# A change to a kernel

A Trainium2 kernel in raw Bass. Each change is traced through the code before it is run; then its result is given, and at the end why.

## The inputs

From the reference program:

~~~python
D_MODEL = 1024
BATCH = 1
SEQ = 512
DEPTH = 1
MLA_HEADS = 8
MLA_NOPE = 64
MLA_ROPE = 32
MLA_V = 64
MLA_Q_LORA = 512
MLA_KV_LORA = 256
DIL_HEADS = 8
DIL_HEAD_DIM = 64
DIL_PATTERNS = ((128, 1), (512, 4), (2048, 16))
DIL_WIDTH = DIL_HEADS * DIL_HEAD_DIM
MIX_WIDTH = MLA_HEADS * MLA_V + DIL_WIDTH
IN_COLS = MLA_Q_LORA + MLA_KV_LORA + MLA_ROPE + 3 * DIL_WIDTH
SPLITS = (MLA_Q_LORA,
          MLA_Q_LORA + MLA_KV_LORA,
          MLA_Q_LORA + MLA_KV_LORA + MLA_ROPE,
          MLA_Q_LORA + MLA_KV_LORA + MLA_ROPE + DIL_WIDTH,
          MLA_Q_LORA + MLA_KV_LORA + MLA_ROPE + 2 * DIL_WIDTH)
D_FF = 2816
CONV_WIDTH = 3
ROPE_THETA = 10000.0
EPS = 1e-6
Q_BLOCK = 128
NEG_INF = -1e30
DEPTH_2 = 2
MIX_WIDTH_2 = D_MODEL
DA_WIDTH = MIX_WIDTH_2 // 2
SC_WIDTH = MIX_WIDTH_2 // 4
LRU_WIDTH = MIX_WIDTH_2 - DA_WIDTH - SC_WIDTH
DA_HEAD_DIM = 64
DA_HEADS = DA_WIDTH // (2 * DA_HEAD_DIM)
NUM_BUCKETS = 32
MAX_DISTANCE = 128
SUBLN_EPS = 1e-5
SC_KERNEL = 3
def setup_inputs(seed=0):
    out = dict(first_inputs(seed))
    for name, value in second_inputs(seed + 1).items():
        if name != "x":
            out[name + "_2"] = value
    return out
def setup_inputs(seed=0):
    import zlib
    import numpy as np
    out = dict(_drawn_inputs(seed))
    spreads = {}
    factors = {'g_mix_norm': 5.883,
     'g_q_lat': 8.0,
     'g_kv_lat': 3.434,
     'g_mla_q_nope': 8.0,
     'g_mla_q_pe': 8.0,
     'g_mla_k_nope': 8.0,
     'g_mla_k_pe': 8.0,
     'g_dil_q': 8.0,
     'g_dil_k': 8.0,
     'b_conv': 4.054,
     'ffn1_norm_2': 4.244,
     'lam_k1_2': 5.199,
     'lam_k2_2': 8.0,
     'subln_gain_2': 20.081,
     'lru_conv_b_2': 113.392,
     'lru_ba_2': 200.0,
     'lru_bx_2': 200.0,
     'ffn2_norm_2': 6.284,
     'final_norm_2': 20.871,
     'lru_wa_2': 28.008,
     'lru_lambda_2': 25.312,
     'lru_conv_w_2': 8.0,
     'lru_wx_2': 8.0}
    for name, (base, spread) in spreads.items():
        noise = np.random.default_rng([zlib.crc32(name.encode()), seed]).standard_normal(out[name].shape)
        drawn = base * np.exp(spread * noise) if base else spread * noise
        out[name] = __import__('jax').numpy.asarray(drawn.astype(out[name].dtype))
    for name, factor in factors.items():
        out[name] = (out[name] * factor).astype(out[name].dtype)
    return out
~~~

## The kernel

This version passes the check below. Parts that the changes do not touch are left out, as marked.

~~~python
from contextlib import ExitStack
import math
import numpy as np
import concourse.bass as bass
from concourse import mybir
from concourse.alu_op_type import AluOpType as ALU
ACT = mybir.ActivationFunctionType
F32 = mybir.dt.float32
F32R = mybir.dt.float32r
I32 = mybir.dt.int32
P = 128
S = 512
D = 1024
DT = D // P
# ... lines 15 to 17 left out
UB = 16
LAYERS = 2
# ... lines 20 to 22 left out
ADA_EARLY = 8
U_ADA = 24
# ... lines 25 to 28 left out
def ffn_units(f):
# ... lines 30 to 32 left out
    return names + [("down" + f, 3 * c + part) for c in range(4) for part in range(3)]
# ... lines 34 to 41 left out
UNITS = split_units()
UNIT = {name: n for n, name in enumerate(UNITS)}
N_QB, N_KVB, N_WO = UNIT["qb", 0], UNIT["kvb", 0], UNIT["wo", 0]
# ... lines 45 to 51 stand in the diff
        out.append(name)
        out += [("ada", a) for a in ADA_AFTER.get(name, ())]
    return out
STREAM = stream_order()
AT = {name: v for v, name in enumerate(STREAM)}
U_PAD = 0
def stored_order():
    out = [("ada", a) for a in range(ADA_EARLY, U_ADA)]
# ... lines 60 to 69 left out
    at, n = {}, 0
# ... lines 71 to 73 left out
        at[name] = n
# ... lines 75 to 77 left out
    at, n = {}, 0
# ... lines 79 to 81 left out
        at[name] = n
        n += w
    return at, n
COL, NCOL = column_plan()
LCOL, NLCOL = layer_plan()
CONST = {name: n * P for n, name in enumerate(("ident", "ones", "perm64", "permq"))}
QAT = {3: (0, 0, 0), 2: (1, 0, 512), 0: (1, 384, 896), 1: (2, 0, 1024)}
# ... lines 89 to 100 left out
LOG_EXP = "natural_log_exp_and_others"
SUB_EPS = 1e-5
class Signals:
# ... lines 104 to 106 left out
    def inc(self, kind, *step, by=1):
        if kind not in self.sems:
            self.sems[kind] = self.ctx.enter_context(self.nc.semaphore("s_" + kind))
        self.count[kind] = self.count.get(kind, 0) + by
        if self.built:
            assert self.value[step] == (kind, self.count[kind]), (kind, step)
        else:
            assert step not in self.value, step
            self.value[step] = (kind, self.count[kind])
        return self.sems[kind], by
    def land(self, kind, *step):
        return self.inc(kind, *step, by=16)
    def at(self, *step):
        if not self.built:
            return None, 0
        kind, v = self.value[step]
        return self.sems[kind], v
# ... lines 124 to 128 left out
def build(nc, wstream, ada_in, x_in, pos_in, cols_in, layer_in, const_in, strip_in, bucket_in, rel_in, lru_in, y_out):
    scratch = nc.dram_tensor("bias_by_distance", (8, 640), F32, kind="Internal").ap()
    strips_dram = nc.dram_tensor("bias_strips", (8, P, S), F32, kind="Internal").ap()
    with ExitStack() as ctx:
        sig = Signals(nc, ctx)
        inc, land, at = sig.inc, sig.land, sig.at
# ... lines 135 to 141 left out
        raw = [place(f"raw{s}", [P, UB, P]) for s in range(2)]
# ... lines 143 to 145 left out
        ahi = place("ahi", [P, DT, S], F32R)
        alo = place("alo", [P, DT, S], F32R)
# ... lines 148 to 150 left out
        def region(name, tile, shape, dt=F32):
            return place(name, shape, dt, big + int(tile * TILE))
        const = place("const", [P, len(CONST) * P])
        cols = place("cols", [P, NCOL])
        lc = [place(f"lc{l}", [P, NLCOL]) for l in range(LAYERS)]
        bd = [place(f"bd{l}", [P, 4, P]) for l in range(LAYERS)]
        mod = place("mod", [P, 48])
        gcol = place("gcol", [P, 16])
        small = place("small", [P, 16])
# ... lines 160 to 163 left out
        lsmall = [place(f"lsmall{l}", [P, 32]) for l in range(LAYERS)]
        sq = [place(f"sq{s}", [P, S]) for s in range(2)]
        tmp = [place(f"tmp{s}", [P, S]) for s in range(4)]
        rstd = place("rstd", [P, S])
# ... lines 168 to 173 stand in the diff
        qn, qp, kn = region("qn", 17, [P, 4, S]), region("qp", 21, [P, 2, S]), region("kn", 4, [P, 4, S])
        qt, kt_ = region("qt", 9, [P, 8, S]), region("kt", 17, [P, 8, S])
        mla_out = [(region(f"mla_hi{i}", 9 + 2 * i, [P, S], F32R), region(f"mla_lo{i}", 10 + 2 * i, [P, S], F32R)) for i in range(4)]
        vt, zv = region("vt", 25, [P, 4, S]), region("zv", 17, [P, 4, S])
        sin_dil, cos_dq, cos_dk = (region(name, 29 + n, [P, S]) for n, name in enumerate(("sin_dil", "cos_dq", "cos_dk")))
        strip_row = region("strip_row", 32, [P, S])
        kv_hi, kv_lo = region("kv_hi", 33, [P, 2, S], F32R), region("kv_lo", 35, [P, 2, S], F32R)
        angles = [region("angle_dil", 34, [P, S]), region("angle_mla", 35, [P, S])]
        pos_i, rel = region("pos_i", 36, [1, S], I32), region("rel", 33, [32, 8])
        sin_mla, cos_q, cos_k = (region(name, 37 + n, [P, S]) for n, name in enumerate(("sin_mla", "cos_q", "cos_k")))
        onehot, dist = region("onehot", 38, [32, 2 * 640]), region("dist", 25, [8, 640])
        E = [region(f"E{s}", 33 + 2.5 * s, [P, PACKED]) for s in range(2)]
# ... lines 186 to 213 left out
        vtok2 = region("vtok2", 34.5, [P, 4, P])
        strip2 = [[region(f"strip{h}{m}", 35.5 + 2 * h + m, [P, S]) for m in range(2)] for h in range(2)]
        otok = tmp[0]
        W = [region(f"W{n}", 39.5 + n, [P, S]) for n in range(4)] + [tmp[3]]
        def C(name, w=P):
            return const[:, CONST[name]:CONST[name] + w]
        def col(name, j=0):
            return cols[:, COL[name] + j:COL[name] + j + 1]
        def lcol(l, name, j=0):
            return lc[l][:, LCOL[name] + j:LCOL[name] + j + 1]
        def bank(b, m=P, n=S, lo=0):
            return ps[lo:lo + m, b, 0:n]
# ... lines 226 to 231 stand in the diff
            if f == "c":
                return col("ffn1_0", j)
            return lcol(int(f[1]), "mix" if f[0] == "1" else "next", j)
# ... lines 235 to 267 left out
        def pe_program(pe):
            def mm3(out, s, b, m, rhi, rlo, start, stop, home=None):
                wh, wl = (w[:, b, 0:m] for w in home or (whi[s], wlo[s]))
                pe.matmul(out, wh, rhi, start=start, stop=False)
                pe.matmul(out, wl, rhi, start=False, stop=False)
                return pe.matmul(out, wh, rlo, start=False, stop=stop)
            def unit(u, banks, inputs, parts, order=range(DT), width=P):
                pe.wait_ge(*at("lo", u))
                for kt in order:
                    if inputs:
                        pe.wait_ge(*at(*inputs(kt)))
                    for m in range(2):
                        hi, lo = parts(kt)
                        ins = mm3(bank(banks[m]), u % 2, kt * 2 + m, P, hi, lo, kt == order[0], kt == order[-1], (hi_of(u), lo_of(u)))
                ins.then_inc(*inc("unit", "unit", u))
            def a_parts(kt):
                return ahi[:, kt, :], alo[:, kt, :]
            def total(b, key):
                pe.matmul(bank(b), C("ones"), rstd[:], start=True, stop=True).then_inc(*inc("total", "total", key))
            def total_last(key, last):
                pe.wait_ge(*at("added", key, DT - 2))
                pe.wait_ge(*at(last, 3))
# ... lines 290 to 302 stand in the diff
                for m in range(2):
                    for e in range(2):
                        ins = pe.matmul(ps[:, b, lo + m:lo + m + 1], part[:, e, P * m:P * (m + 1)], C("ones")[:, 0:1],
# ... lines 306 to 332 stand in the diff
                    ins = pe.matmul(ps[0:17, 3, :], sel[:, SEL_LQ:SEL_LQ + 17], sq[j % 2][:], start=(j == 0), stop=False)
# ... lines 334 to 345 stand in the diff
            unit(2, (0, 1), None, a_parts)
            for j in range(2, 4):
                lat_sum("q", j)
            def kv_weights(kt, e, at_, m):
                return tuple(by_heads(w[N_KVB % 2])[:, kt, e, at_:at_ + m] for w in (whi, wlo))
            def product(t):
                b = projected_bank(t)
                if t == "pe":
                    u, m = UNIT["z", 18], 96
                    blocks = [(whi[u % 2][:, 2 * kt, 0:m], wlo[u % 2][:, 2 * kt, 0:m], ahi[:, kt, :], alo[:, kt, :]) for kt in range(DT)]
# ... lines 356 to 379 left out
                ins.then_inc(*(inc("unit", "unit", u) if t in UNIT_ENDS else inc("tile_mm", "tile_mm", t)))
# ... lines 381 to 399 left out
            def turn(t):
                tile, rows, by, _, _ = source(t)
# ... lines 402 to 430 left out
            def head_scores(h, *free):
# ... lines 432 to 443 left out
                for i in Q_ORDER:
                    b, off, _ = QAT[i]
# ... lines 446 to 500 left out
                    ins.then_inc(*(inc("unit", "unit", u) if m else inc("tile_mm", "z_mm", j)))
# ... lines 502 to 580 left out
                    ins.then_inc(*(inc("unit", "unit", u) if c % 4 == 3 else inc("tile_mm", "wo_part", c)))
# ... lines 582 to 589 left out
                    ins.then_inc(*(inc("unit", "unit", u) if c % 4 == 3 else inc("tile_mm", "wo_rest", c)))
# ... lines 591 to 652 left out
                                ins.then_inc(*(inc("unit", "unit", u) if m else inc("tile_mm", "end_mm")))
# ... lines 654 to 752 left out
                    ins.then_inc(*(inc("unit", "unit", u) if c % 4 == 3 else inc("tile_mm", "out_part", l, c)))
# ... lines 754 to 765 left out
                        ins.then_inc(*(inc("unit", "unit", u) if c % 4 == 3 else inc("tile_mm", "out_rest", l, c)))
# ... lines 767 to 842 left out
        def act_program(act):
            def split(u):
                act.wait_ge(*at("raw", AT[UNITS[u]]))
                if u == N_UP:
                    act.wait_ge(*at("mix", HEADS - 1))
                elif u >= 2:
# ... lines 849 to 861 stand in the diff
                for m in range(2 if gain else 0):
                    j = j0 + m
                    act.wait_ge(*at(name, j))
                    if gain:
                        if j == 0 and banks_done:
                            act.wait_ge(*at(*banks_done))
                        act.activation(ahi[:, j, :], x[:, j, :], ACT.Copy, scale=gain(j)).then_inc(*inc("a_hi", "a_hi", sum_key, j))
                for m in range(2):
# ... lines 870 to 872 left out
                    act.activation(sq[m][:], x[:, j, :], ACT.Square).then_inc(*inc("x_sq", "x_sq", sum_key, j))
            def modulated(key, g, sh):
                for j in range(DT):
                    act.wait_ge(*at("scaled", key, j))
                    act.activation(ahi[:, j, :], tmp[j % 4][:], ACT.Identity, bias=mod[:, sh + j:sh + j + 1])\
                        .then_inc(*inc("a_hi", "a_hi", key, j))
            act.dma_start(cols[:], cols_in).then_inc(*land("d_cols", "cols"))
# ... lines 880 to 912 stand in the diff
                act.activation(a[:, 8:10], lc[l][:, LCOL["lambda"]:LCOL["lambda"] + 2], ACT.Abs).then_inc(*inc("decay_act", "decay_abs", l))
                act.wait_ge(*at("decay_abs", l))
# ... lines 915 to 930 stand in the diff
                act.activation(hi[:, j, :], bank(b), ACT.Copy, scale=col(gain, j)).then_inc(*inc("lat_hi", "lat_hi", kind, j))
                if j >= 2 or kind == "kv":
                    act.wait_ge(*at("lat_sum", "q", j - 2 if kind == "q" else j + 2))
                act.activation(sq[j % 2][:], bank(b), ACT.Square).then_inc(*inc("lat_sq", "lat_sq", kind, j))
# ... lines 935 to 937 left out
            for n, (cos, sin) in enumerate(((cos_dq, sin_dil), (cos_q, sin_mla))):
                act.wait_ge(*at("angle_ok", n))
                act.activation(sin[:], angles[n][:], ACT.Sin)
                act.activation(tmp[n][:], angles[n][:], ACT.Abs).then_inc(*inc("angle_abs", "angle_abs", n))
                act.wait_ge(*at("angle_abs", n))
                act.activation(cos[:], tmp[n][:], ACT.Sin, bias=HALF_PI, scale=-1.0).then_inc(*inc("table", "table", n))
# ... lines 944 to 946 left out
            def split_queries(g):
                u = N_QB + g
                act.wait_ge(*at("raw", AT["qb", g]))
                act.wait_ge(*at("unit", u - 2))
                for n, (a, b, lo, w) in enumerate(QUERY_PARTS):
                    act.activation(by_tile(whi[u % 2])[:, :, a:b].rearrange("p k (h d) -> p k h d", h=4),
                                   of_queries(raw[AT["qb", g] % 2], lo, w), ACT.Copy).then_inc(*inc("hi", *(("hi", u) if n else ("hi_q", u))))
# ... lines 954 to 957 left out
            def squares(t, rows, b):
# ... lines 959 to 963 left out
                act.activation(sq[n % 2][0:rows, :], bank(b, rows), ACT.Square).then_inc(*inc("tile", "tile", t))
            def projected(t):
                b = projected_bank(t)
                act.wait_ge(*(at("unit", UNIT_ENDS[t]) if t in UNIT_ENDS else at("tile_mm", t)))
                if t[0] == "v":
                    act.activation(vt[:, t[1], :], bank(b), ACT.Copy).then_inc(*inc("tile", "tile", t))
                else:
                    tile, rows, _, _, _ = source(t)
                    act.activation(tile, bank(b, rows), ACT.Copy)
                    squares(t, rows, b)
            def z_out(j, b):
                u = UNIT["z", 6 + j - j % 2]
                act.wait_ge(*(at("unit", u) if j % 2 else at("z_mm", j)))
# ... lines 977 to 979 left out
                else:
                    act.activation(zv[:, j - 8, :], bank(b), ACT.Copy).then_inc(*inc("tile", "tile", ("z", j)))
            def head_seed(kind, b, n, out, bias):
                act.wait_ge(*at("stat", {"q": ("qp", 1), "kv": ("kn", 3), "z": ("z", 7)}[kind]))
                act.activation(out[0:n, :], ps[0:n, b, :], ACT.Ln, bias=bias).then_inc(*inc("head_seed", "head_log", kind))
                act.wait_ge(*at("head_log", kind))
                act.activation(out[0:n, :], out[0:n, :], ACT.Exp, scale=-0.5).then_inc(*inc("head_seed", "head_seed", kind))
            def split_kv():
                act.wait_ge(*at("raw", AT["kvb", 0]))
                act.wait_ge(*at("unit", N_KVB - 2))
                for kt in range(2):
                    for e in range(2):
                        act.activation(by_heads(whi[N_KVB % 2])[:, kt, e, :].rearrange("p (h d) -> p h d", h=8),
                                       of_heads(raw[AT["kvb", 0] % 2])[:, kt, :, e, :], ACT.Copy).then_inc(*inc("hi", *(("hi", N_KVB) if kt and e else ("hi_kv", kt, e))))
# ... lines 994 to 1251 left out
            root(6, "end")
        def dve_program(dve):
            def split(u):
                dve.wait_ge(*at("hi", u))
                r = AT[UNITS[u]] % 2
                dve.tensor_tensor(lo_of(u)[:], raw[r][:], hi_of(u)[:].bitcast(F32), ALU.subtract).then_inc(*inc("lo_dve", "lo", u))
# ... lines 1258 to 1264 stand in the diff
                dve.tensor_tensor(sq[1][:], rstd[:], rstd[:], ALU.mult).then_inc(*inc("rstd", "seed_2", key))
                dve.wait_ge(*at("seed_2", key))
                dve.scalar_tensor_tensor(sq[1][:], bank(6), -0.5 / D, sq[1][:], ALU.mult, ALU.mult).then_inc(*inc("rstd", "seed_m", key))
                dve.wait_ge(*at("seed_m", key))
                dve.scalar_tensor_tensor(rstd[:], sq[1][:], 1.5, rstd[:], ALU.add, ALU.mult).then_inc(*inc("rstd", "rstd", key))
            def clear(key):
                dve.memset(rstd[:], D * 1e-6 / P).then_inc(*inc("clear", "clear", key))
            def add_square(key, j):
                dve.wait_ge(*at("x_sq", key, j))
                dve.wait_ge(*(at("added", key, j - 1) if j else at("clear", key)))
                dve.tensor_tensor(rstd[:], rstd[:], sq[j % 2][:], ALU.add).then_inc(*inc("added", "added", key, j))
            def residual(step, name, scale, gain, sum_key, j0):
                dve.wait_ge(*at(*step))
                if sum_key == "end" and j0 == DT - 2:
                    j = DT - 2
                    dve.scalar_tensor_tensor(x[:, j, :], bank(2), scale(j), x[:, j, :], ALU.mult, ALU.add).then_inc(*inc("x", name, j))
                    add_square("end", j)
                    dve.wait_ge(*at("unit", len(UNITS) - 1))
# ... lines 1283 to 1288 left out
                if gain:
                    for m in range(2):
                        j = j0 + m
                        dve.wait_ge(*at("a_hi", sum_key, j))
# ... lines 1293 to 1296 left out
            def modulated(key, root_key, n_gain, g, sh):
                dve.wait_ge(*at("rstd", root_key))
                dve.wait_ge(*at("gain", n_gain))
                for j in range(DT + 1):
                    if j < DT:
                        if j >= 4:
                            dve.wait_ge(*at("a", key, j - 4))
                        dve.scalar_tensor_tensor(tmp[j % 4][:], x[:, j, :], gcol[:, g + j:g + j + 1], rstd[:], ALU.mult, ALU.mult)\
                            .then_inc(*inc("scaled", "scaled", key, j))
                    if j > 0:
                        n = j - 1
                        dve.wait_ge(*at("a_hi", key, n))
                        dve.scalar_tensor_tensor(alo[:, n, :], tmp[n % 4][:], mod[:, sh + n:sh + n + 1], ahi[:, n, :].bitcast(F32),
                                                 ALU.add, ALU.subtract).then_inc(*inc("a", "a", key, n))
            def scaled_gain(n, g, c):
                dve.tensor_scalar(gcol[:, 8 * n:8 * n + 8], mod[:, c:c + 8], 1.0, None, ALU.add).then_inc(*inc("gain", "gain_1", n))
                dve.wait_ge(*at("gain_1", n))
                dve.tensor_tensor(gcol[:, 8 * n:8 * n + 8], gcol[:, 8 * n:8 * n + 8], cols[:, COL[g]:COL[g] + 8], ALU.mult)\
                    .then_inc(*inc("gain", "gain", n))
# ... lines 1316 to 1328 stand in the diff
                    else:
                        dve.wait_ge(*at("ada_part", a, kt - 2))
                        dve.scalar_tensor_tensor(y, w, c, y, ALU.mult, ALU.add).then_inc(*inc("ada_part", "ada_part", a, kt))
            def ada_out(a, b, lo):
                dve.wait_ge(*at("ada_mm", a))
                dve.tensor_tensor(mod[:, 2 * a:2 * a + 2], ps[:, b, lo:lo + 2], cols[:, COL["b_ada"] + 2 * a:COL["b_ada"] + 2 * a + 2], ALU.add)\
# ... lines 1335 to 1368 stand in the diff
            dve.scalar_tensor_tensor(dist[:, 512:640], ps[0:8, 1, 0:128], 8.0, onehot[0:8, 1152:1280], ALU.mult, ALU.add)\
                .then_inc(*inc("dist", "dist"))
            def latent(kind, j, b, hi, lo, gain):
                dve.wait_ge(*at("lat_sq", kind, j))
                dve.scalar_tensor_tensor(lo[:, j, :], bank(b), col(gain, j), hi[:, j, :].bitcast(F32), ALU.mult, ALU.subtract)\
                    .then_inc(*inc("lat_lo", "lat_lo", kind, j))
            def angle(n):
                a, m = angles[n][:], tmp[2 + n][:]
                dve.wait_ge(*at("angle", n))
                dve.wait_ge(*at("a", "first", DT - 1))
                dve.tensor_scalar(m, a, 1.0 / TWO_PI, MAGIC, ALU.mult, ALU.add).then_inc(*inc("angle", "turns_m", n))
                dve.wait_ge(*at("turns_m", n))
                dve.tensor_scalar(m, m, -MAGIC, None, ALU.add).then_inc(*inc("angle", "turns", n))
                dve.wait_ge(*at("turns", n))
                for i, c in enumerate((C1, C2, C3)):
                    dve.scalar_tensor_tensor(a, m, -c, a, ALU.mult, ALU.add).then_inc(*inc("angle", "reduced", n, i))
                    dve.wait_ge(*at("reduced", n, i))
                dve.tensor_scalar(a, a, 3.1415925, -3.1415925, ALU.min, ALU.max).then_inc(*inc("angle", "angle_ok", n))
# ... lines 1387 to 1409 left out
            for l in range(LAYERS):
                a = lsmall[l]
                dve.wait_ge(*at("decay_1", l))
                dve.tensor_scalar(a[:, 14:16], a[:, 10:12], -1.0, None, ALU.add).then_inc(*inc("decay", "decay_d", l))
# ... lines 1414 to 1416 left out
                dve.tensor_tensor(a[:, 14:16], a[:, 14:16], a[:, 16:18], ALU.add).then_inc(*inc("decay", "decay_n", l))
                dve.wait_ge(*at("decay_n", l))
                dve.reciprocal(a[:, 14:16], a[:, 14:16]).then_inc(*inc("decay", "decay_r", l))
                dve.wait_ge(*at("decay_ln", l))
                dve.tensor_tensor(a[:, 12:14], a[:, 12:14], a[:, 16:18], ALU.add).then_inc(*inc("decay", "decay_t0", l))
# ... lines 1422 to 1427 left out
                dve.tensor_tensor(a[:, 12:14], a[:, 12:14], a[:, 18:20], ALU.subtract).then_inc(*inc("decay", "decay_t3", l))
# ... lines 1429 to 1436 left out
            def sine(t):
                _, rows, _, _, sin = source(t)
# ... lines 1439 to 1451 left out
            def head(t, b):
                dve.wait_ge(*at("scale", t))
                tile, rows, _, _, _ = source(t)
# ... lines 1455 to 1872 left out
            root("end")
            dve.wait_ge(*at("rstd", "end"))
            for j in range(DT):
                dve.wait_ge(*at("x_sq", "end", j))
                dve.scalar_tensor_tensor(x[:, j, :], x[:, j, :], col("final", j), rstd[:], ALU.mult, ALU.mult).then_inc(*inc("y", "y", j))
# ... lines 1878 to 1883 stand in the diff
            pool.memset(own[:], 1.0).then_inc(*inc("constants", "own_clear"))
            pool.wait_ge(*at("own_clear"))
            pool.memset(sel[:, SEL_LQ:SEL_LQ + 16], 1e-6 / 512)
# ... lines 1887 to 1895 left out
            pool.wait_ge(*at("sel"))
            pool.wait_ge(*at("const"))
            pool.tensor_tensor(own[0:10, 3:4], C("ident")[0:10, 8:9], C("ident")[0:10, 9:10], ALU.add).then_inc(*inc("constants", "own_a"))
# ... lines 1899 to 1904 stand in the diff
            pool.dma_start(strips_dram, bass.AP(tensor=scratch.tensor, offset=P - 1, ap=[[640, 8], [-1, P], [1, S]]))\
                .then_inc(*land("d_strips", "strips"))
            def rotate(t):
                tile, rows, _, cos, _ = source(t)
                n = TURNED.index(t)
                pool.wait_ge(*at("turned_t", t))
                pool.wait_ge(*at("cosines", 0 if t[0] == "z" else 1))
                pool.tensor_tensor(tile, tile, cos[0:rows, :], ALU.mult).then_inc(*inc("rotated", "cos_t", t))
# ... lines 1913 to 1919 stand in the diff
            for t in ("pe", ("qp", 0), ("qp", 1)):
                rotate(t)
            pool.wait_ge(*at("head", ("qp", 1)))
            pool.dma_start(kt_[64:96, :, :], kpe[64:96, :].unsqueeze(1).broadcast_to([32, 8, S])).then_inc(*land("d_kpe", "k_pe"))
# ... lines 1924 to 1926 left out
            pool.dma_start(strip_row[:], strip_in[1]).then_inc(*land("d_dil", "strip", 1))
            def strip(l, h, m):
                pool.wait_ge(*at("strips"))
                pool.dma_start(strip2[h % 2][m][:], strips_dram[2 * h + m]).then_inc(*land(f"d_strip{h % 2}{m}", "strip2", l, h, m))
            def feed_forward(f):
                if f == "c":
                    return
                for i in range(HALF):
                    for m in range(2):
                        pool.wait_ge(*at("silu", f, i, m))
                        pool.tensor_tensor(tmp[m][:], tmp[m][:], rstd[:], ALU.mult).then_inc(*inc("silu_r", "silu_r", f, i, m))
# ... lines 1938 to 1963 left out
        def sp_program(sp):
            def load(v):
                name, slot, sem = STREAM[v], raw[v % 2], f"ld{v % 2}"
                if v >= 2:
                    gone = STREAM[v - 2]
                    sp.wait_ge(*(at("ada_part", gone[1], DT - 1) if gone[0] == "ada" else at("lo", UNIT[gone])))
                if name[0] == "wo" or name[0][:4] == "wout":
                    pair, half = name[1] % 2, name[1] // 2 if name[0] == "wo" else 1 - name[1] // 2
                    for n in range(2):
                        sp.dma_start(slot[:, 8 * n:8 * n + 8, :], wstream[STORED["w_o" + name[0][2:], 2 * pair + n]][:, 8 * half:8 * half + 8, :])\
# ... lines 1974 to 1981 stand in the diff
                load(v)
            for j, n in ((0, 2), (2, 2), (4, 2), (6, 1), (7, 1)):
                sp.wait_ge(*at("y", j + n - 1))
                sp.dma_start(y_out[:, j:j + n, :], x[:, j:j + n, :]).then_inc(*land(f"d_side{j}", "out", j))
            for j in (0, 2, 4, 6, 7):
                sp.wait_ge(*at("out", j))
        programs = ((sp_program, nc.sync), (act_program, nc.scalar), (pe_program, nc.tensor), (dve_program, nc.vector),
                    (pool_program, nc.gpsimd))
        for program, _ in programs:
# ... lines 1991 to 1993 left out
        for program, engine in programs:
# ... lines 1995 to 2003 left out
def wide_order(n, first=0):
# ... lines 2005 to 2008 left out
        for part in range(3):
# ... lines 2010 to 2022 left out
    for kt in range(DT):
# ... lines 2024 to 2049 left out
def columns_of(plan, n, vectors):
    out = np.zeros((P, n), np.float32)
    for name, a in vectors.items():
        a = np.asarray(a).reshape(-1)
        w = -(-a.size // P)
        full = np.zeros(w * P, a.dtype)
# ... lines 2056 to 2058 left out
def constants():
    ident = np.eye(P)
    ones = np.ones((P, P))
# ... lines 2062 to 2089 left out
def kernel(**inputs):
# ... lines 2091 to 2097 left out
    cols = columns_of(COL, NCOL, {
# ... lines 2099 to 2143 left out
~~~

## The check

Each version is built for the chip and then run in the instruction-level simulator with its race detector on. The run must end, and the outputs must be finite and agree with the reference within bounds. A version can fail by a data race, a semaphore race, a deadlock, NaN or inf, wrong values, a read of memory that it has not written, or a refusal by the build. The simulator fills memory that was never written with NaN and refuses most reads of bytes that still belong to an earlier tile.

## Change 1, to the kernel above

~~~diff
--- before.py
+++ after.py
@@ -45,7 +45,8 @@
 N_GATE, N_UP = UNIT["gatec", 0], UNIT["upc", 0]
 ADA_AFTER = {("qb", 0): (8,), ("qb", 1): (9,), ("kvb", 0): (10,), ("z", 6): (11,), ("z", 8): (12, 13),
              ("z", 10): (14, 15), ("z", 12): (16, 17), ("z", 14): (18, 19)} | {("upc", 2 * n + 2): (20 + n,) for n in range(4)}
-BY_DVE = (1, 3, 5, 6, 7) + tuple(range(ADA_EARLY, U_ADA))
+BY_DVE = tuple(range(ADA_EARLY, U_ADA))
+EARLY = (0, 4, 1, 5, 2, 6, 3, 7)
 def stream_order():
     out = []
     for name in UNITS:
@@ -168,6 +169,8 @@
         stat = [place(f"stat{s}", [P, 16]) for s in range(4)]
         ps = ctx.enter_context(nc.psum_tensor("ps", [P, 8, S], F32))
         early = region("early", 0, [P, ADA_EARLY, UB, P])
+        c32 = region("c32", 33.25, [P, DT, 32])
+        part = [region(f"part{i}", 42 + 0.5 * i, [P, 2 * P]) for i in range(2)]
         lat_hi, lat_lo = region("lat_hi", 0, [P, 4, S], F32R), region("lat_lo", 4, [P, 4, S], F32R)
         zq, zk = region("zq", 0, [P, 4, S]), region("zk", 4, [P, 4, S])
         kpe = region("kpe", 8, [P, S])
@@ -226,6 +229,7 @@
         EPS, HALF_PI = small[:, 0:1], small[:, 2:3]
         ONE = small[:, 3:4]
         SILU_C = small[:, 8:16]
+        ONE_32ND = small[:, 4:5]
         def ffn_scale(f, j):
             return mod[:, 40 + j:41 + j] if f == "c" else 0.5
         def ffn_gain(f, j):
@@ -290,13 +294,34 @@
                 pe.matmul(bank(6), C("ones"), rstd[:], start=True, stop=False)
                 pe.wait_ge(*at("x_sq", key, DT - 1))
                 pe.matmul(bank(6), C("ones"), sq[1][:], start=False, stop=True).then_inc(*inc("total", "total", key))
+            def ada_rows(a):
+                k = EARLY.index(a)
+                pe.wait_ge(*at("early", a))
+                if k:
+                    pe.wait_ge(*at("ada_copy", EARLY[k - 1]))
+                for kt in range(DT):
+                    g = 32 * (kt % 4)
+                    ins = pe.matmul(ps[g:g + 32, 0, 0:2 * P], c32[:, kt, :], early[:, a, 2 * kt:2 * kt + 2, :].rearrange("p b n -> p (b n)"),
+                                    start=(kt < 4), stop=(kt >= 4))
+                ins.then_inc(*inc("ada_rows", "ada_rows", a))
             def ada_columns(a):
-                pe.wait_ge(*at("early", a))
+                k = EARLY.index(a)
+                pe.wait_ge(*at("ada_copy", a))
+                if k:
+                    pe.wait_ge(*at("mod", EARLY[k - 1]))
                 for m in range(2):
-                    for kt in range(DT):
-                        ins = pe.matmul(ps[:, 7, 2 * a + m:2 * a + m + 1], early[:, a, kt * 2 + m, :], SILU_C[:, kt:kt + 1],
-                                        start=(kt == 0), stop=(kt == DT - 1))
+                    ins = pe.matmul(ps[:, 2, 2 * a + m:2 * a + m + 1], part[k % 2][:, P * m:P * m + P], ONE_32ND, start=True, stop=True)
                 ins.then_inc(*inc("ada_mm", "ada_mm", a))
+            def x_sum(j):
+                pe.wait_ge(*at("x_sq", "x", j))
+                pe.matmul(bank(3), C("ones"), sq[j % 2][:], start=(j == 0), stop=(j == DT - 1))\
+                    .then_inc(*(inc("x_sum", "x_sum", j) if j < DT - 1 else inc("total", "total", "x")))
+            def first(kts):
+                for kt in kts:
+                    pe.wait_ge(*at("a", "first", kt))
+                    for m in range(2):
+                        ins = mm3(bank(4 + m), 0, kt * 2 + m, P, ahi[:, kt, :], alo[:, kt, :], kt == 0, kt == DT - 1)
+                return ins
             def ada_sums(a, b, lo):
                 pe.wait_ge(*at("ada_part", a, DT - 1))
                 part = acc(a)[:].rearrange("p (e n) -> p e n", e=2)
@@ -306,27 +331,52 @@
                                         start=(e == 0), stop=(e == 1))
                 ins.then_inc(*inc("ada_mm", "ada_mm", a))
             pe.wait_ge(*at("silu_c"))
-            ada_columns(0)
+            ada_rows(0)
             pe.wait_ge(*at("const"))
             pe.wait_ge(*at("pos_f"))
-            pe.matmul(bank(2), C("ones")[0:1, :], tmp[1][0:1, :], start=True, stop=True).then_inc(*inc("pos", "pos"))
+            pe.matmul(bank(1), C("ones")[0:1, :], tmp[1][0:1, :], start=True, stop=True).then_inc(*inc("pos", "pos"))
+            ada_columns(0)
+            x_sum(0)
+            x_sum(1)
+            ada_rows(4)
+            x_sum(2)
+            x_sum(3)
+            ada_columns(4)
+            x_sum(4)
+            x_sum(5)
+            ada_rows(1)
+            x_sum(6)
+            x_sum(7)
+            ada_columns(1)
+            ada_rows(5)
+            for _ in range(3):
+                pe.matmul(bank(7), C("ones"), x[:, 0, :], start=True, stop=True)
+            ada_columns(5)
+            ada_rows(2)
+            pe.wait_ge(*at("lo", 0))
+            first((0,))
             ada_columns(2)
-            ada_sums(1, 7, 2)
-            for j in range(DT):
-                pe.wait_ge(*at("x_sq", "x", j))
-                pe.matmul(bank(3), C("ones"), sq[j % 2][:], start=(j == 0), stop=(j == DT - 1))\
-                    .then_inc(*(inc("x_sum", "x_sum", j) if j < DT - 1 else inc("total", "total", "x")))
+            ada_rows(6)
+            first((1,))
+            ada_columns(6)
+            first((2,))
+            ada_rows(3)
+            first((3,))
+            ada_columns(3)
+            ada_rows(7)
+            first((4,))
+            ada_columns(7)
+            first((5, 6, 7)).then_inc(*inc("unit", "unit", 0))
+            pe.wait_ge(*at("angle", 1))
             for l in range(LAYERS):
                 pe.wait_ge(*at("lam_products", l))
-                ins = pe.matmul(ps[:, 6, 2 * l:2 * l + 2], C("ones")[0:64, :], lsmall[l][0:64, 0:2], start=True, stop=True)
+                ins = pe.matmul(ps[:, 1, 2 * l:2 * l + 2], C("ones")[0:64, :], lsmall[l][0:64, 0:2], start=True, stop=True)
             ins.then_inc(*inc("lam_sum", "lam_sum"))
-            ada_columns(4)
-            ada_sums(3, 7, 6)
             pe.wait_ge(*at("onehot"))
+            pe.wait_ge(*at("ada_copy", 7))
             pe.matmul(ps[0:8, 0, :], rel[:], onehot[:, 0:512], start=True, stop=True)
+            pe.wait_ge(*at("lam_exp"))
             pe.matmul(ps[0:8, 1, 0:128], rel[:], onehot[:, 512:640], start=True, stop=True).then_inc(*inc("dist_mm", "dist_mm"))
-            for a in (5, 6, 7):
-                ada_sums(a, 7, 2 * a)
             def lat_sum(kind, j):
                 pe.wait_ge(*at("lat_sq", kind, j))
                 if kind == "q":
@@ -334,12 +384,9 @@
                 else:
                     ins = pe.matmul(ps[0:10, 2, :], sel[:, SEL_LKV:SEL_LKV + 10], sq[j % 2][:], start=(j == 0), stop=False)
                 ins.then_inc(*inc("lat_sum", "lat_sum", kind, j))
-            unit(0, (4, 5), lambda kt: ("a", "first", kt), a_parts)
-            pe.wait_ge(*at("lam_exp"))
-            pe.wait_ge(*at("mod_early"))
             unit(1, (6, 7), None, a_parts)
             pe.wait_ge(*at("sel"))
-            pe.wait_ge(*at("total_read", "x"))
+            pe.wait_ge(*at("rstd", "x"))
             for j in range(2):
                 lat_sum("q", j)
             pe.wait_ge(*at("dist"))
@@ -849,13 +896,10 @@
                     act.wait_ge(*at("unit", u - 2))
                 act.activation(hi_of(u)[:], raw[AT[UNITS[u]] % 2][:], ACT.Copy).then_inc(*inc("hi", "hi", u))
             def root(b, key):
-                if key == "x":
-                    act.wait_ge(*at("total", key))
-                    act.activation(rstd[:], bank(b), ACT.Sqrt, bias=EPS, scale=1.0 / D).then_inc(*inc("total_read", "total_read", key))
-                    return
-                act.preload_act_table_set(LOG_EXP)
+                if key != "x":
+                    act.preload_act_table_set(LOG_EXP)
                 act.wait_ge(*at("total", key))
-                act.activation(rstd[:], bank(b), ACT.Ln, scale=1.0 / D).then_inc(*inc("total_read", "mean_log", key))
+                act.activation(rstd[:], bank(b), ACT.Ln, bias=EPS if key == "x" else 0.0, scale=1.0 / D).then_inc(*inc("total_read", "mean_log", key))
                 act.wait_ge(*at("mean_log", key))
                 act.activation(rstd[:], rstd[:], ACT.Exp, scale=-0.5).then_inc(*inc("total_read", "total_read", key))
             def residual(name, gain, sum_key, banks_done, j0=0):
@@ -880,33 +924,61 @@
             act.dma_start(pos_i[:], pos_in).then_inc(*land("d_pos", "pos_i"))
             act.dma_start(const[:, 0:2 * P], const_in[:, 0:2 * P]).then_inc(*land("d_const", "const"))
             act.dma_start(const[:, 2 * P:4 * P], const_in[:, 4 * P:6 * P]).then_inc(*land("d_perm", "perm"))
-            act.dma_start(x[:], x_in).then_inc(*land("d_x", "x"))
+            act.dma_start(x[:, 4:8, :], x_in[:, 4:8, :]).then_inc(*land("d_x", "x", 1))
             for l in range(LAYERS):
                 act.dma_start(lc[l][:], layer_in[l]).then_inc(*land("d_lc", "lc", l))
             act.dma_start(rel[:], rel_in).then_inc(*land("d_hot", "rel"))
             act.dma_start(onehot[:], bucket_in[0:32, 0:1280]).then_inc(*land("d_hot", "onehot"))
             act.wait_ge(*at("smalls"))
             act.wait_ge(*at("cols"))
+            act.activation(c32[:], cols[:, COL["c"]:COL["c"] + 8].unsqueeze(2).broadcast_to([P, DT, 32]), ACT.Silu)
             act.activation(SILU_C, cols[:, COL["c"]:COL["c"] + 8], ACT.Silu).then_inc(*inc("silu_c", "silu_c"))
+            act.preload_act_table_set(LOG_EXP)
             for n, (name, lo, w) in enumerate((("g_q", 0, 64), ("g_q", 64, 32), ("g_k", 0, 64), ("freq_mla", 64, 32))):
                 for i in range(P // w):
                     ins = act.activation(gains[w * i:w * i + w, n:n + 1], col(name)[lo:lo + w], ACT.Copy)
             ins.then_inc(*inc("gains", "gains"))
-            act.wait_ge(*at("x"))
             for j in range(DT):
+                if j % 4 == 0:
+                    act.wait_ge(*at("x", j // 4))
                 if j >= 2:
                     act.wait_ge(*at("x_sum", j - 2))
                 act.activation(sq[j % 2][:], x[:, j, :], ACT.Square).then_inc(*inc("x_sq", "x_sq", "x", j))
             act.dma_start(strip_row[:], strip_in[0]).then_inc(*land("d_strip", "strip", 0))
             for l in range(LAYERS):
                 act.dma_start(bd[l][:], lru_in[l]).then_inc(*land("d_bd", "bd", l))
+            root(3, "x")
+            def ada_copy(a):
+                k = EARLY.index(a)
+                act.wait_ge(*at("ada_rows", a))
+                act.wait_ge(*at("ada_mm", EARLY[k - 2]))
+                act.activation(part[k % 2][:], ps[:, 0, 0:2 * P], ACT.Copy).then_inc(*inc("ada_copy_act", "ada_copy", a))
+            def first(j):
+                act.wait_ge(*at("xr", j))
+                act.wait_ge(*at("gain0", j // 2))
+                act.activation(ahi[:, j, :], tmp[j % 4][:], ACT.Identity, bias=mod[:, j:j + 1], scale=gcol[:, j:j + 1])\
+                    .then_inc(*inc("a_hi", "a_hi", "first", j))
+            split(0)
+            first(0)
+            first(1)
+            ada_copy(2)
+            first(2)
+            first(3)
+            ada_copy(6)
             act.wait_ge(*at("perm"))
             for name, by, gain in (("k", "permq", "g_k"), ("dq", "perm64", "g_dq"), ("dk", "perm64", "g_dk")):
                 act.activation(turn_by[name][:], C(by), ACT.Copy, scale=col(gain))
+            first(4)
+            ada_copy(3)
+            first(5)
+            ada_copy(7)
             act.wait_ge(*at("turn_clear"))
             for i in range(4):
                 ins = act.activation(turn_by["q"][32 * i:32 * i + 32, 32 * i:32 * i + 32], C("permq")[64:96, 64:96], ACT.Copy, scale=col("g_q")[64:96])
             ins.then_inc(*inc("turn_by", "turn_by"))
+            first(6)
+            first(7)
+            split(1)
             for l in range(LAYERS):
                 a = lsmall[l]
                 act.wait_ge(*at("lc", LAYERS - 1))
@@ -915,16 +987,12 @@
                 act.activation(a[:, 8:10], a[:, 8:10], ACT.Exp, scale=-1.0).then_inc(*inc("decay_act", "decay_e", l))
             act.wait_ge(*at("lam_sum"))
             for l in range(LAYERS):
-                ins = act.activation(lsmall[l][:, 2:4], ps[:, 6, 2 * l:2 * l + 2], ACT.Exp)
+                ins = act.activation(lsmall[l][:, 2:4], ps[:, 1, 2 * l:2 * l + 2], ACT.Exp)
             ins.then_inc(*inc("decay_act", "lam_exp"))
             for l in range(LAYERS):
                 a = lsmall[l]
                 act.wait_ge(*at("decay_1", l))
                 act.activation(a[:, 12:14], a[:, 10:12], ACT.Ln).then_inc(*inc("decay_act", "decay_ln", l))
-            root(3, "x")
-            for u in range(2):
-                split(u)
-            modulated("first", 0, 0)
             def latent(kind, j, b, hi, gain, u=None):
                 if u is not None:
                     act.wait_ge(*at("unit", u))
@@ -1258,7 +1326,12 @@
             def root(key):
                 dve.wait_ge(*at("total_read", key))
                 if key == "x":
-                    dve.reciprocal(rstd[:], rstd[:]).then_inc(*inc("rstd", "rstd", key))
+                    dve.tensor_scalar(sq[0][:], bank(3), -0.5 / D, -0.5e-6, ALU.mult, ALU.add).then_inc(*inc("rstd", "mean", key))
+                    dve.tensor_tensor(sq[1][:], rstd[:], rstd[:], ALU.mult).then_inc(*inc("rstd", "seed_2", key))
+                    dve.wait_ge(*at("seed_2", key))
+                    dve.tensor_tensor(sq[1][:], sq[1][:], sq[0][:], ALU.mult).then_inc(*inc("rstd", "seed_m", key))
+                    dve.wait_ge(*at("seed_m", key))
+                    dve.scalar_tensor_tensor(rstd[:], sq[1][:], 1.5, rstd[:], ALU.add, ALU.mult).then_inc(*inc("rstd", "rstd", key))
                     return
                 if key not in ("wo", "end"):
                     dve.wait_ge(*at("added", key, DT - 1))
@@ -1316,13 +1389,12 @@
             def ada_acc(a):
                 k = BY_DVE.index(a)
                 part = acc(a)[:].rearrange("p (e n) -> p e n", e=2)
-                dve.wait_ge(*(at("early", a) if a < ADA_EARLY else at("raw", AT["ada", a])))
+                dve.wait_ge(*at("raw", AT["ada", a]))
                 dve.wait_ge(*at("silu_c"))
                 if k >= 2:
                     dve.wait_ge(*at("ada_mm", BY_DVE[k - 2]))
                 for kt in range(DT):
-                    w = (early[:, a, 2 * kt:2 * kt + 2, :] if a < ADA_EARLY else raw[AT["ada", a] % 2][:, 2 * kt:2 * kt + 2, :])\
-                        .rearrange("p b n -> p (b n)")
+                    w = raw[AT["ada", a] % 2][:, 2 * kt:2 * kt + 2, :].rearrange("p b n -> p (b n)")
                     c, y = SILU_C[:, kt:kt + 1], part[:, kt % 2, :]
                     if kt < 2:
                         dve.tensor_scalar(y, w, c, None, ALU.mult).then_inc(*inc("ada_part", "ada_part", a, kt))
@@ -1335,34 +1407,73 @@
                     .then_inc(*inc("mod", "mod", a))
             dve.wait_ge(*at("pos_i"))
             dve.tensor_copy(tmp[1][0:1, :], pos_i[:]).then_inc(*inc("pos_f", "pos_f"))
-            ada_acc(1)
+            def ada_copy(a):
+                k = EARLY.index(a)
+                dve.wait_ge(*at("ada_rows", a))
+                dve.tensor_copy(part[k % 2][:], ps[:, 0, 0:2 * P]).then_inc(*inc("ada_copy", "ada_copy", a))
+            def first_gain(n):
+                dve.wait_ge(*at("mod", 4 + n))
+                dve.scalar_tensor_tensor(gcol[:, 2 * n:2 * n + 2], mod[:, 8 + 2 * n:10 + 2 * n], 1.0, cols[:, COL["g_mix"] + 2 * n:COL["g_mix"] + 2 * n + 2],
+                                         ALU.add, ALU.mult).then_inc(*inc("gain", "gain0", n))
+            def first_full(j):
+                dve.wait_ge(*at("xr", j))
+                dve.wait_ge(*at("gain0", j // 2))
+                dve.wait_ge(*(at("a", "first", j - 2) if j >= 2 else at("rstd", "x")))
+                dve.tensor_scalar(sq[j % 2][:], tmp[j % 4][:], gcol[:, j:j + 1], mod[:, j:j + 1], ALU.mult, ALU.add).then_inc(*inc("full", "full", j))
+            def first_low(j):
+                dve.wait_ge(*at("full", j))
+                dve.wait_ge(*at("a_hi", "first", j))
+                dve.tensor_tensor(alo[:, j, :], sq[j % 2][:], ahi[:, j, :].bitcast(F32), ALU.subtract).then_inc(*inc("a", "a", "first", j))
+            ada_copy(0)
             dve.wait_ge(*at("pos"))
             dve.wait_ge(*at("gains"))
             for n, f in enumerate((col("freq_dil"), gains[:, 3:4])):
-                dve.tensor_scalar(angles[n][:], bank(2), f, None, ALU.mult).then_inc(*inc("angle", "angle", n))
-            ada_acc(3)
+                dve.tensor_scalar(angles[n][:], bank(1), f, None, ALU.mult).then_inc(*inc("angle", "angle", n))
+            ada_out(0, 2, 0)
+            ada_copy(4)
+            ada_out(4, 2, 8)
+            first_gain(0)
+            ada_copy(1)
+            ada_out(1, 2, 2)
+            root("x")
+            ada_copy(5)
+            ada_out(5, 2, 10)
+            first_gain(1)
+            first_full(0)
+            first_full(1)
+            split(0)
+            first_low(0)
+            first_full(2)
+            first_low(1)
+            first_full(3)
+            ada_out(2, 2, 4)
+            first_low(2)
+            first_low(3)
+            ada_out(6, 2, 12)
+            first_gain(2)
+            first_full(4)
+            first_full(5)
+            first_low(4)
+            ada_out(3, 2, 6)
+            first_low(5)
+            ada_out(7, 2, 14)
+            first_gain(3)
+            first_full(6)
+            first_full(7)
+            first_low(6)
+            first_low(7)
+            split(1)
             for l in range(LAYERS):
                 dve.wait_ge(*at("lc", LAYERS - 1))
                 for n in range(2):
                     ins = dve.tensor_tensor(lsmall[l][0:64, n:n + 1], lcol(l, "lam", 2 * n)[0:64], lcol(l, "lam", 2 * n + 1)[0:64], ALU.mult)
                 ins.then_inc(*inc("lam_products", "lam_products", l))
                 dve.tensor_tensor(lsmall[l][:, 6:7], lcol(l, "subln"), lcol(l, "sub_scale"), ALU.mult)
-            ada_acc(5)
             for l in range(LAYERS):
                 a = lsmall[l]
                 dve.wait_ge(*at("decay_e", l))
                 dve.tensor_scalar(a[:, 10:12], a[:, 8:10], 1.0, None, ALU.add).then_inc(*inc("decay", "decay_1", l))
                 dve.tensor_scalar(a[:, 18:20], lc[l][:, LCOL["lambda"]:LCOL["lambda"] + 2], 0.0, None, ALU.min)
-            root("x")
-            for a in (6, 7):
-                ada_acc(a)
-            dve.wait_ge(*at("ada_mm", 7))
-            dve.tensor_tensor(mod[:, 0:16], ps[:, 7, 0:16], cols[:, COL["b_ada"]:COL["b_ada"] + 16], ALU.add).then_inc(*inc("mod", "mod_early"))
-            dve.wait_ge(*at("mod_early"))
-            scaled_gain(0, "g_mix", 8)
-            split(0)
-            modulated("first", "x", 0, 0, 0)
-            split(1)
             dve.wait_ge(*at("dist_mm"))
             dve.wait_ge(*at("onehot"))
             dve.scalar_tensor_tensor(dist[:, 0:512], ps[0:8, 0, :], 8.0, onehot[0:8, 640:1152], ALU.mult, ALU.add)
@@ -1878,6 +1989,7 @@
         def pool_program(pool):
             pool.memset(small[:, 0:1], 1e-6)
             pool.memset(small[:, 2:3], math.pi / 2)
+            pool.memset(small[:, 4:5], 1.0 / 32)
             pool.memset(small[:, 3:4], 1.0).then_inc(*inc("constants", "smalls"))
             pool.memset(turn_by["q"][:], 0.0).then_inc(*inc("constants", "turn_clear"))
             pool.memset(sel[:], 0.0).then_inc(*inc("constants", "sel_clear"))
@@ -1899,6 +2011,11 @@
             pool.wait_ge(*at("own_a"))
             pool.tensor_scalar(KV_EPS, own[0:10, 3:4], 1e-6 - 1e-12, 1e-12, ALU.mult, ALU.add)
             pool.tensor_scalar(Q_EPS, C("ident")[0:17, 16:17], 1e-6 - 1e-12, 1e-12, ALU.mult, ALU.add).then_inc(*inc("constants", "own"))
+            pool.wait_ge(*at("rstd", "x"))
+            for j in range(DT):
+                if j >= 4:
+                    pool.wait_ge(*at("a", "first", j - 4))
+                pool.tensor_tensor(tmp[j % 4][:], x[:, j, :], rstd[:], ALU.mult).then_inc(*inc("xr", "xr", j))
             pool.wait_ge(*at("dist"))
             pool.dma_start(scratch, dist[:]).then_inc(*land("d_scratch", "scratch"))
             pool.wait_ge(*at("scratch"))
@@ -1913,7 +2030,7 @@
                 pool.wait_ge(*at("sin", t))
                 pool.wait_ge(*at("cos_t", t))
                 pool.tensor_tensor(tile, tile, tmp[n % 2][0:rows, :], ALU.add).then_inc(*inc("rotated", "roped", t))
-            pool.wait_ge(*at("mod_early"))
+            pool.wait_ge(*at("mod", 7))
             pool.tensor_copy(rows[0:17, :].rearrange("p (r n) -> p r n", n=64), C("ident")[0:17, 0:16].unsqueeze(2).broadcast_to([17, 16, 64]))
             pool.tensor_copy(rows_4[0:17, :].rearrange("p (r n) -> p r n", n=32), C("ident")[0:17, 8:17].unsqueeze(2).broadcast_to([17, 9, 32]))\
                 .then_inc(*inc("rows", "rows"))
@@ -1974,8 +2091,9 @@
                             .then_inc(*(land(sem, "raw", v) if n else land(sem, "raw_half", v)))
                 else:
                     sp.dma_start(slot[:], wstream[STORED[name]]).then_inc(*land(sem, "raw", v))
-            for a in range(ADA_EARLY):
-                if a == 6:
+            sp.dma_start(x[:, 0:4, :], x_in[:, 0:4, :]).then_inc(*land("d_x0", "x", 0))
+            for a in EARLY:
+                if a == 2:
                     load(0)
                 sp.dma_start(early[:, a], ada_in[a]).then_inc(*land(f"d_side{a}", "early", a))
             for v in range(1, len(STREAM)):
~~~

### Trace

**1. Hunks in order.**
- Tables: `BY_DVE` keeps only 8..23; `EARLY = (0,4,1,5,2,6,3,7)`.
- Buffers: `c32` at tile 33.25, `part[0..1]` at 42 and 42.5, `ONE_32ND = small[:, 4:5]`.
- PE: `ada_rows` (bank 0), `ada_columns` (bank 2), `x_sum` (bank 3), `first` (banks 4, 5), three unread matmuls into bank 7; pos and lam move to bank 1; unit 0 is interleaved; `lat_sum` waits `rstd`.
- ACT: `root` for "x" becomes Ln/Exp; `x` loads in two halves; `c32`, `ada_copy`, `first`; splits move.
- DVE: Newton step for "x"; `ada_copy`, `first_gain`, `first_full`, `first_low`; early `ada_acc` and `mod_early` go.
- Pool: memset of `small[:, 4:5]`; `xr` loop into `tmp`; wait on `("mod", 7)`.
- SP: x half 0, then early tiles in `EARLY` order, `load(0)` before a=2.

**2. Space and aliases.** A region tile holds [P, S] fp32, 2 KiB. `early` takes 8*16*128*4 = 64 KiB, tiles 0 to 32. `c32` is 8*32*4 = 1 KiB, tiles 33.25 to 33.75. `rel` occupies 32 bytes at 33, `strip_row` 32 to 33, the angles start at 34, and `onehot` ends at 38+2.5 = 40.5. The two `part` buffers cover 42 to 43, below the end of `W` at 43.5. `kv_hi` (33 to 35) comes after unit results, hence after `c32` has been read. Regions in the omitted lines cannot be checked, nor whether `KV_EPS` or another name owns column 4 of `small`.

**3. Arithmetic of the early modulation.** For kt 0..3 the outputs are quadrants 0, 32, 64, 96 with `start=True`; kt 4..7 return to the same quadrants with `start=False`. Does the start at kt=1 destroy kt=0? The Trainium skill's PSUM page makes the zero region bank × written quadrant, so no. M=32 at start partition 96 is a legal column tile; N=256 fits a bank. Every row in a quadrant holds the same sum of two products. The second matmul sums 128 rows times 1/32, giving all eight terms once. `part` is [P,256], and slices 0:128 and 128:256 match m=0, 1.

**4. First reads.** `c32` is written before `SILU_C` on ACT, whose inc is `silu_c`; PE waits it before row 0. ACT passed `smalls` first, and the memset of column 4 precedes that inc on Pool, so `ONE_32ND` is also ordered. Bias columns in `cols` reach DVE through `ada_mm`, PE and `silu_c`.

**5. Bank 0 and `part` reuse.** `ada_rows(EARLY[k])` waits for `ada_copy` of k-1, so no write meets a read in bank 0. The DVE copies have no `ada_mm` wait. At k=2 (a=1), `part[0]` was read for a=0, but `ada_out(0)` already waited that `ada_mm`; at k=3 `ada_out(4)` does the same. ACT copies k=4..7 wait `EARLY[k-2]`: 1, 5, 2, 6. At k=7, a=7 reuses `part[1]` from a=6 and waits `ada_mm` 6. Semaphores `ada_copy` and `ada_copy_act` each have one writer.

**6. Bank 2.** `ada_columns` waits `mod` of the preceding tile. The later KV sum writes bank 2: is DVE's last read finished? PE waited `a first 7`; `first_full(7)` waited gain0 3, which waited `mod` 7. That chain closes it.

**7. Banks 1 and 3.** Pos goes to bank 1; DVE reads it for both angles. PE waits `("angle", 1)` before lam, and `lam_exp` before the distance matmul. Bank 0 waits `ada_copy` 7 first. In bank 3, ACT reads for Ln, then DVE after `total_read`; `lat_sum` waits `rstd`, the fourth inc of the sequence, so the DVE read at "mean" is over.

**8. Newton.** `sq[0] = -0.5*sum/D - 0.5e-6`, `sq[1] = y²*sq[0]`, `rstd = (sq[1]+1.5)*y`: the right step for mean + 1e-6. Is `mean` finished before it is read? Waiting `seed_2` needs count 2, and `mean` is count 1. Both `sq` buffers were last read by x_sum 6 and 7, ahead of `total`.

**9. `tmp` and `sq` rotation.** Pool j=0 writes `tmp[0]` after `rstd`. `tmp[1]` held pos for PE; DVE waited `pos` before `root`. At j=4 Pool waits `a first 0`; `first_low(0)` waited both `full` 0 and `a_hi` 0, the two readers of `tmp[0]`. At j=7 it waits a 3. `first_full(j)` waits a j-2, the reader of `sq[j%2]`; j=0, 1 wait `rstd`. Pool's reads of `rstd` end before `first_full(7)` passes xr 7, so a later DVE clear is safe.

**10. Values for `first`.** ACT j=2 uses `gcol[:,2]` and `mod[:,2]`. Gain0 1 waits mod 5; `mod` counts 0,4,1,5, so mod 1 is included. For j=6, gain0 3 waits mod 7 and includes 3. The low part is the DVE full value minus rounded `ahi`; a small difference in rounding is absorbed. Two fp32 pointer scalars in one `tensor_scalar` are legal.

**11. Deadlock walk.** PE rows 0 and pos come before columns 0, which needs DVE copy 0. x_sum j needs ACT squares, which need the x loads and, from j=2, x_sum j-2. Columns 4, 1, 5 need copies from DVE; `root` waits ACT, whose total is issued before columns 1. Middle: PE first(0) needs lo 0, a_hi 0, a 0; DVE reaches them after `ada_out(5)`. ACT copy 2 needs rows 2, issued before first(0). DVE `ada_out(2)` needs columns 2, which follows first(0) only. Columns 6 needs copy 6, after ACT first(3), and mod 2. Does DVE low 5 block? It needs ACT first(5), after copy 3, whose rows 3 are issued after first(2). End: copy 7 needs rows 7, after columns 3; `ada_out(7)` releases gain0 3, then j=6, 7. No cycle appears. Afterwards lam products, `lam_exp` and `dist_mm` proceed forward.

**12. Unit 0 weights.** `first` passes no `home`, so it reads `whi[0]`, `wlo[0]`, whereas `unit` passed `hi_of(0)`. Their definition is omitted; `whi[u % 2]` for other units agrees. PE waits `lo` 0. The start flags at kt=0 are in banks 4, 5, untouched by the interleaved banks 0 and 2. The bank 7 matmuls read landed x and are overwritten by unit 1's start on the same queue.

**13. Removed waits and names.** `mod_early` guarded bank 7 and Pool's `rows`. Bank 7 has no engine reader before unit 1 now. `mod` 7 follows every early read. `ada_acc(8)` and (9) lose their wait, but no earlier accumulator reader exists. `("x",0)` and `("x",1)` could collide with a residual name in omitted lines; no printed line does so. Whether an omitted statement rebinds `part` also stays unseen.

**14. Weighing.** No fault follows from the printed lines. The riskiest access is the Pool/ACT/DVE rotation through `tmp`, closed by `pool.wait_ge(*at("a", "first", j - 4))` with both reader waits behind `a`. Residual doubt lies in omitted aliases. The forecast is a pass.

Verdict before the run: it passes the check (chance of passing: 82 in 100).

### Result

The version passed the check.

## Why change 1 passed

A near version failed with a data race:

~~~text
RaceCondition: Single-core race (core 0)
WRITE(part0_88) without proper synchronization with prior op WRITE(onehot_123) that updates s_d_hot to 32, but this WRITE only waited on s_d_hot >= 0. The prior op is SDMA packets on HWDGE queue of Activation (qActDynamicHW) engines 0,1,2,3,4,5,6,7,8,9,10,11,12,13,14,15 (#8 on engine 0).
Prior Instruction I-663 : ACT DMACopy out=[dt.float32@onehot_123_set:[[1280, 32], [1, 1280]]] in=[dt.float32@bucket_in_set:[[1408, 32], [1, 1280]]] queue=qActDynamicHW mode=Copy oob_is_err=True cce_op=AluOpType.bypass single_packet=False ant_dge_precooked=True  update:S[s_d_hot]+=16
[cut]
~~~

From that version to this one:

~~~diff
--- before.py
+++ after.py
@@ -171,5 +171,5 @@
         early = region("early", 0, [P, ADA_EARLY, UB, P])
         c32 = region("c32", 33.25, [P, DT, 32])
-        part = [region(f"part{i}", 40 + 0.5 * i, [P, 2 * P]) for i in range(2)]
+        part = [region(f"part{i}", 42 + 0.5 * i, [P, 2 * P]) for i in range(2)]
         lat_hi, lat_lo = region("lat_hi", 0, [P, 4, S], F32R), region("lat_lo", 4, [P, 4, S], F32R)
         zq, zk = region("zq", 0, [P, 4, S]), region("zk", 4, [P, 4, S])
~~~

The easiest thing to break was the home of `part`. `onehot` is placed at tile 38 with shape `[32, 2 * 640]`. That is 1280 fp32, or 5120 bytes a partition, so with 2 KiB tiles it ends at 40.5. Its load is issued on the ACT queue, and only much later code waits for it. `ada_copy(0)` on DVE waits for `ada_rows` alone, and that chain says nothing about `onehot` having landed.

The near version put `part[0]` at 40 to 40.5, over `onehot` columns 1024 to 1279 on 32 partitions. The message names exactly that pair: `WRITE(part0_88)` against `WRITE(onehot_123)`, which brings `s_d_hot` to 32 while the later write waited for 0. The engine is cut from the message; it is likely the DVE copy for a=0. `dist` reads those columns, so either order of the writes could corrupt data there.

Here `42 + 0.5 * i` gives 42 to 42.5 and 42.5 to 43, clear of 40.5, so no wait on `onehot` is needed. The rule, from the code and the message, is that a write over a DMA's destination must be ordered after that DMA's completion, for which a wait for its full count serves. The Trainium skill's DMA page says the same of completion: only the full increment means that the data has landed.

On a chip. No chip run of this version is shown, and a pass in the simulator leaves that open.

The trace in hindsight. The forecast was right. Step 2 decided it: it put the end of `onehot` at 40.5 and `part` at 42 to 43, the separation that the near version lacks. It did not say that the `onehot` load is still in flight at the first copy, and step 14 named the `tmp` rotation as the riskiest access instead. Steps 2, 12 and 13 left open column 4 of `small`, other omitted regions, `hi_of(0)`, a rebound `part` and the `("x", n)` names; the pass settles these for the simulator only.

To carry over. When a change places a new scratch buffer in a hand-addressed region, compute in bytes where each neighbour ends, and check for every overlapping DMA destination that the first write is ordered after that DMA's completion, for which a wait on its full count serves, and after the last read of its data; if that data is read only later, keep the two apart.
